# A change to a kernel

A Trainium2 kernel in raw Bass. Each change is traced through the code before it is run; then its result is given, and at the end why.

## The inputs

From the reference program:

~~~python
D_MODEL = 2048
BATCH = 1
SEQ = 256
DEPTH = 1
CHUNK = 64
Q_BLOCK = 128
HEAD_DIM = 128
SB_HEADS = 8
DN_HEADS = 8
SB_WIDTH = SB_HEADS * HEAD_DIM
DN_WIDTH = DN_HEADS * HEAD_DIM
MIX_WIDTH = SB_WIDTH + DN_WIDTH
SHORT_CONV = 4
FFN_CONV = 3
D_FF = 5632
IN_COLS = 3 * SB_WIDTH + 4 * DN_WIDTH + 2 * DN_HEADS
EPS = 1e-6
kernel_name = "sb_gdn_hybrid_convffn_block"
_drawn_inputs = setup_inputs
def setup_inputs(seed: int = 0) -> dict:
    key = jax.random.key(seed)
    ks = jax.random.split(key, 20)
    f32 = jnp.float32
    nrm = lambda k, shape, s: jax.random.normal(k, shape, f32) * s
    gain = lambda k, shape: 1.0 + 0.05 * jax.random.normal(k, shape, f32)
    dt = jnp.exp(jax.random.uniform(ks[5], (DEPTH, DN_HEADS), f32, math.log(1e-3), math.log(1e-1)))
    return {
        "x": jax.random.normal(ks[0], (BATCH, SEQ, D_MODEL), f32),
        "w_in": nrm(ks[1], (DEPTH, D_MODEL, IN_COLS), D_MODEL ** -0.5),
        "sb_out_gain": gain(ks[2], (DEPTH, HEAD_DIM)),
        "dn_conv_w": nrm(ks[3], (DEPTH, SHORT_CONV, 3 * DN_WIDTH), SHORT_CONV ** -0.5),
        "dn_a_log": jnp.log(jax.random.uniform(ks[4], (DEPTH, DN_HEADS), f32, 1.0, 16.0)),
        "dn_dt_bias": dt + jnp.log(-jnp.expm1(-dt)),
        "dn_out_gain": gain(ks[6], (DEPTH, HEAD_DIM)),
        "w_out": nrm(ks[7], (DEPTH, MIX_WIDTH, D_MODEL), MIX_WIDTH ** -0.5),
        "ln_mix_pre": gain(ks[8], (DEPTH, D_MODEL)),
        "ln_mix_post": gain(ks[9], (DEPTH, D_MODEL)),
        "w_up": nrm(ks[10], (DEPTH, D_MODEL, 2 * D_FF), D_MODEL ** -0.5),
        "ffn_conv_w": nrm(ks[11], (DEPTH, FFN_CONV, 2 * D_FF), FFN_CONV ** -0.5),
        "ffn_conv_b": nrm(ks[12], (DEPTH, 2 * D_FF), 0.01),
        "w_down": nrm(ks[13], (DEPTH, D_FF, D_MODEL), D_FF ** -0.5),
        "ln_ffn_pre": gain(ks[14], (DEPTH, D_MODEL)),
        "ln_ffn_post": gain(ks[15], (DEPTH, D_MODEL)),
    }
def setup_inputs(seed=0):
    import zlib
    import numpy as np
    out = dict(_drawn_inputs(seed))
    spreads = {}
    factors = {'dn_out_gain': 2.669, 'ffn_conv_b': 7.09}
    for name, (base, spread) in spreads.items():
        noise = np.random.default_rng([zlib.crc32(name.encode()), seed]).standard_normal(out[name].shape)
        drawn = base * np.exp(spread * noise) if base else spread * noise
        out[name] = __import__('jax').numpy.asarray(drawn.astype(out[name].dtype))
    for name, factor in factors.items():
        out[name] = (out[name] * factor).astype(out[name].dtype)
    return out
~~~

## The kernel

This version passes the check below. Parts that the changes do not touch are left out, as marked.

~~~python
from contextlib import ExitStack
import numpy as np
import concourse.bass as bass
from concourse import mybir
P = 128
T = 256
D = 2048
KT = D // P
DFF = 5632
FT = DFF // P
HEADS = 8
NJ = T // P
EPS = 1e-6
QSCALE = float(P) ** -0.5
# ... lines 15 to 19 left out
RING = 8
AHEAD = 6
BATCHES = 2
BH = HEADS // BATCHES
IN_GROUPS = 14
# ... lines 25 to 32 left out
DOWN_CHUNKS = 2 * HALF_CHUNKS
CHUNKS = IN_CHUNKS + OUT_CHUNKS + UP_CHUNKS + DOWN_CHUNKS
LEVELS = 7
# ... lines 36 to 51 stand in the diff
    f32 = mybir.dt.float32
    f32r = mybir.dt.float32r
    ALU = mybir.AluOpType
    ACT = mybir.ActivationFunctionType
    ctx = ExitStack()
    with ctx:
# ... lines 58 to 66 left out
        ident = sb("ident", [P, P])
        ones = sb("ones", [P, P])
        gains = sb("gains", [P, 4, KT])
        hgains = sb("hgains", [P, 2])
# ... lines 71 to 80 left out
        base = (nc.sbuf_base + 63) // 64 * 64
        xhl = nc.alloc_sbuf_tensor_at("xhl", [P, KT, 2, T], f32r, offset=base)
# ... lines 83 to 86 left out
        arena = nc.alloc_sbuf_tensor_at("arena", [P, room], f32, offset=base)
        act = nc.alloc_sbuf_tensor_at("ffn_act", [P, FT, 2, T], f32r, offset=base)
        used = [0]
        def cut(n):
            a = used[0]
            used[0] += n
            assert used[0] <= room, (used[0], room)
            return arena[:, a:a + n]
        proj = cut(56 * T).rearrange("p (n t) -> p n t", t=T)
        tmat = cut(UNITS * P).rearrange("p (u n) -> p u n", n=P)
        tmatT = cut(UNITS * P).rearrange("p (u n) -> p u n", n=P)
        ltri = cut(UNITS * P).rearrange("p (u n) -> p u n", n=P)
        qa = cut(UNITS * P).rearrange("p (u n) -> p u n", n=P)
        kb = cut(2 * T).rearrange("p (b t) -> p b t", t=T)
        dm = cut(2 * T).rearrange("p (b t) -> p b t", t=T)
        lmask = cut(LEVELS * P).rearrange("p (l n) -> p l n", n=P)
        xb = cut(2 * 4 * P).rearrange("p (b u n) -> p b u n", b=2, n=P)
# ... lines 104 to 109 stand in the diff
        squ = full
        small = xb[0:8, :, :, :].rearrange("p b u n -> p (b u n)").rearrange("p (r t) -> p r t", t=T)
        small2 = bb[0:8, :, :, :].rearrange("p b u n -> p (b u n)").rearrange("p (r t) -> p r t", t=T)
        conv = proj[:, 52:56, :]
        mixo = arena[:, 0:KT * T].rearrange("p (n t) -> p n t", t=T)
# ... lines 115 to 122 left out
        ps = [ctx.enter_context(nc.psum_tensor(f"bank{i}", [P, 512], f32)) for i in range(8)]
# ... lines 124 to 128 left out
        bank_free = sem("bank_free")
# ... lines 130 to 134 left out
        def s(name):
            if name not in T_:
                T_[name] = sem(name)
            return T_[name]
        sums = [0]
        def square_sum(pool, step, src, k, buf, slot):
            if k == 0:
                if sums[0]:
                    pool.wait_ge(s("ss_mm"), sums[0])
                ins = pool.tensor_tensor(ssum[:, :], src[:, k, :], src[:, k, :], ALU.mult)
                sums[0] += 1
            else:
                step(pool.tensor_tensor(buf[:, slot, :], src[:, k, :], src[:, k, :], ALU.mult))
                ins = pool.tensor_tensor(ssum[:, :], ssum[:, :], buf[:, slot, :], ALU.add)
            if k == KT - 1:
# ... lines 150 to 162 stand in the diff
            b, r = divmod(i, 4)
            t0 = 8 * (r // 2) + BH * b + 2 * (r % 2)
            return proj[:, t0:t0 + 2, :]
        def eg(h):
            return tmat[:, h % BH, :]
        def flat(v):
# ... lines 169 to 207 stand in the diff
        @block.sync
        def _(sp):
            for q in range(NX):
# ... lines 211 to 223 left out
        def _(pool):
            n = [0]
            def step(ins):
                n[0] += 1
                ins.then_inc(s("pool_step"), 1)
                pool.wait_ge(s("pool_step"), n[0])
            pool.memset(ones[:, :], 1.0).then_inc(const_ready, 1)
            step(pool.memset(ident[:, :], 0.0))
            pool.affine_select(out=ident[:, :], in_=ident[:, :], compare_op=ALU.not_equal, fill=1.0, base=0,
                               pattern=[[-1, P]], channel_multiplier=1).then_inc(const_ready, 1)
# ... lines 234 to 239 stand in the diff
                m = lmask[:, lv, :].rearrange("p (a b r) -> p a b r", b=2, r=w)
                step(pool.memset(lmask[:, lv, :], 1.0))
                step(pool.affine_select(out=m, in_=m, compare_op=ALU.is_ge, fill=0.0, base=-1,
                                        pattern=[[0, na], [1, 2], [0, w]], channel_multiplier=0))
                step(pool.affine_select(out=m, in_=m, compare_op=ALU.is_ge, fill=0.0, base=0,
                                        pattern=[[-2 * w, na], [0, 2], [0, w]], channel_multiplier=1))
                pool.affine_select(out=m, in_=m, compare_op=ALU.is_ge, fill=0.0, base=w - 1,
                                   pattern=[[2 * w, na], [0, 2], [0, w]], channel_multiplier=-1
# ... lines 248 to 252 left out
            for b in range(BATCHES):
                for i in range(4 * b, 4 * b + 4):
# ... lines 255 to 262 left out
                    pool.tensor_tensor(l2_squares(i).rearrange("p (a t) -> p a t", t=T), l2_pair(i), l2_pair(i),
                                       ALU.mult).then_inc(s("qk_sq"), 1)
                for h in range(BH * b, BH * b + BH):
                    pool.wait_ge(s("dexp"), h + 1)
                    d = dm[:, h % 2, :].rearrange("p (j c) -> p j c", j=2)
                    pool.affine_select(out=d, in_=d, compare_op=ALU.is_ge, fill=0.0, base=0,
                                       pattern=[[0, 2], [1, P]], channel_multiplier=-1).then_inc(s("dmask"), 1)
            pool.wait_ge(bank_free, 4 + 4 * (8 + HEADS // GROUP))
            for h in range(HEADS):
                pool.tensor_scalar(proj[:, 32 + h, :], proj[:, 32 + h, :], QSCALE, 0.0, ALU.mult, ALU.add
                                   ).then_inc(s("sbq"), 1)
            pool.wait_ge(s("dn_done"), 1)
            step(pool.memset(xb[:, 0, 0, :], -1.0))
# ... lines 276 to 294 stand in the diff
            for k in range(KT):
                pool.wait_ge(s("h_tile"), k + 1)
                square_sum(pool, step, res, k, squ[:, 0:2, :], k % 2)
# ... lines 298 to 303 left out
            with pool.Fori(0, UP_STEPS) as i:
                for q in range(GROUP):
                    pool.wait_ge(s("act_hi"), i * 4 + (q + 1))
                    pool.tensor_tensor(act[:, bass.ds(i * 4 + q, 1), 1, :].rearrange("p a t -> p (a t)"),
                                       prod[:, q % 2, :],
                                       act[:, bass.ds(i * 4 + q, 1), 0, :].rearrange("p a t -> p (a t)").bitcast(f32),
                                       ALU.subtract).then_inc(s("act_lo"), 1)
# ... lines 311 to 314 left out
        def _(act_e):
# ... lines 316 to 353 left out
            def follow(place):
                while at[0] < place:
                    at[0] += 1
                    p = at[0]
                    g, r = divmod(p, 16)
                    if p < 16 * IN_GROUPS:
                        split(g, AHEAD + r)
                    if (p - 13) % 16 < GROUP and 13 <= p < 16 * IN_GROUPS + 1:
                        group_halves((p - 13) // 16, (p - 13) % 16)
                    if r == 10 and 1 <= g <= 8:
                        t0 = GROUP_TILE[g - 1]
                        if g % 4:
                            act_e.wait_ge(s("conv_done"), 4 * (g - 1 - (g - 1) // 4) + 4)
                            src = conv[:, :, :]
                        else:
                            act_e.wait_ge(bank_free, 4 * g + 4)
                            src = proj[:, t0:t0 + 4, :]
                        nc.scalar.activation(proj[:, t0:t0 + 4, :], src, ACT.Silu).then_inc(s("silu_done"), 1)
            follow(0)
            n = [0]
            def step(ins):
                n[0] += 1
                ins.then_inc(s("act_step"), 1)
                act_e.wait_ge(s("act_step"), n[0])
            act_e.wait_ge(s("ba_done"), 1)
            nc.scalar.activation(small[:, 0, :], ps[4][0:8, 0:T], ACT.Exp, scale=-1.0).then_inc(s("eb"), 1)
# ... lines 380 to 382 left out
            nc.scalar.activation(gate[:, 2:3], gate[:, 0:1], ACT.Exp).then_inc(s("ga"), 1)
            nc.scalar.activation(small2[:, 0, :], small[:, 3, :], ACT.Ln, bias=1.0).then_inc(s("ga"), 1)
            follow(4)
            act_e.wait_ge(s("gc_ready"), 2)
            nc.scalar.activation(small2[:, 1, :], rows[:, 1, :], ACT.Exp).then_inc(s("eg_row"), 1)
            nc.scalar.activation(rows[:, 3, 0:P], rows[:, 1, 0:P], ACT.Exp, scale=-1.0, bias=rows[:, 1, P - 1:P]
# ... lines 389 to 399 stand in the diff
                    nc.scalar.activation(dm[:, h % 2, :], dm[:, h % 2, :], ACT.Exp).then_inc(s("dexp"), 1)
                    nc.scalar.activation(eg(h), ps[4 + h % 2][:, T + P:2 * T], ACT.Exp).then_inc(s("eg_ready"), 1)
                for i in range(2 * LEVELS * b, 2 * LEVELS * (b + 1)):
                    follow(PLACE["x", i] + 1)
# ... lines 404 to 406 left out
                    nc.scalar.activation(xb[:, i % 2, :, :], ps[4][:, :] if i % 2 == 0 else ps[5][:, :], ACT.Copy
                                         ).then_inc(s("x_sb"), 1)
                follow(PLACE["w", b] + 1)
                act_e.wait_ge(s("w_mm"), b + 1)
                nc.scalar.activation(neg_w, ps[5][:, :], ACT.Copy, scale=-1.0).then_inc(s("w_sb"), 1)
# ... lines 412 to 460 stand in the diff
                act_e.wait_ge(s(inv), 1)
                nc.scalar.activation(rstd[:, :], vrow[:, :], ACT.Sqrt).then_inc(s(rs), 1)
            for k in range(KT):
                act_e.wait_ge(s("hn_f"), k + 1)
                nc.scalar.activation(xhl[:, k, 0, :], full[:, k, :], ACT.Copy).then_inc(s("hn_hi"), 1)
# ... lines 466 to 471 left out
            def act_hi(i, q):
                act_e.wait_ge(s("prod_ready"), i * 4 + (q + 5))
                nc.scalar.activation(act[:, bass.ds(i * 4 + q, 1), 0, :].rearrange("p a t -> p (a t)"),
                                     prod[:, q % 2, :], ACT.Copy).then_inc(s("act_hi"), 1)
# ... lines 476 to 515 left out
        def _(dve):
            V = nc.vector
            n = [0]
            def step(ins):
                n[0] += 1
                ins.then_inc(s("dve_step"), 1)
                dve.wait_ge(s("dve_step"), n[0])
# ... lines 523 to 562 left out
            def follow(place):
                while at[0] < place:
                    at[0] += 1
                    p = at[0]
                    g, r = divmod(p, 16)
                    if p < 16 * IN_GROUPS:
                        split(g, AHEAD + r)
                    if (p - 13) % 16 < GROUP and 13 <= p < 16 * IN_GROUPS + 1:
                        g_, j = divmod(p - 13, 16)
                        if g_ == IN_GROUPS - 1 and j == 0:
                            dve.wait_ge(s("silu_done"), 8)
                        added(4 * g_ + j, j, j, proj[:, GROUP_TILE[g_] + j, :])
                    if r in (1, 3, 5, 7) and 1 <= g <= 7 and g != 4:
                        conv_tile(g - 1, r // 2)
# ... lines 577 to 584 left out
            for j in range(NJ):
                V.tensor_tensor_scan(rows[:, 1, j * P:(j + 1) * P], small[:, 2, 0:P], small[:, 1, j * P:(j + 1) * P],
                                     0.0, ALU.mult, ALU.add).then_inc(s("gc_ready"), 1)
            dve.wait_ge(s("eg_row"), 1)
            V.tensor_tensor(rows[:, 2, :], rows[:, 0, :], small2[:, 1, :], ALU.mult).then_inc(s("bg_row"), 1)
            follow(11)
# ... lines 591 to 606 stand in the diff
                    follow(PLACE["bc", h] + 1)
                    dve.wait_ge(s("bc_mm"), h + 1)
# ... lines 609 to 612 left out
                    for j in range(NJ):
                        ins = V.tensor_scalar(dm[:, b, j * P:(j + 1) * P], ps[4 + b][:, T + j * P:T + (j + 1) * P],
                                              cols[:, j, h:h + 1], 0.0, ALU.subtract, ALU.min)
                    ins.then_inc(s("ddiff"), 1)
# ... lines 617 to 651 left out
                for i in range(i0, i0 + 2 * LEVELS):
# ... lines 653 to 655 left out
                    for t_, bank in ((tmat, 6), (tmatT, 7)):
# ... lines 657 to 659 left out
                        ins = V.tensor_tensor(v, v, ps[bank][:, :], ALU.subtract)
                    ins.then_inc(s("t_ready"), 1)
                    if i + 3 < i0 + 2 * LEVELS:
                        level_b(i + 3)
                follow(PLACE["u", batch] + 1)
                dve.wait_ge(s("u_mm"), batch + 1)
                V.tensor_copy(v_new[0], ps[4][:, :]).then_inc(s("v0_sb"), 1)
# ... lines 667 to 701 stand in the diff
                for j in range(GROUP):
                    if j:
                        split(g, AHEAD + 12 + j)
                    dve.wait_ge(half_ready, g * 4 + (j + 1))
                    V.tensor_tensor(mixo[:, bass.ds(g * 4 + (j - 4 * IN_GROUPS), 1), :].rearrange("p a t -> p (a t)"),
                                    ps[j][:, 0:T], halfs[j % 4], ALU.add).then_inc(bank_free, 1)
                    dve.wait_ge(bank_free, g * 4 + (j + 5))
                    V.memset(mark[:, 0:1], 0.0).then_inc(s("mixo_tile"), 1)
            def inverse(idx, name, bank):
                dve.wait_ge(s("ss_mm"), idx)
                step(V.tensor_scalar(vrow[:, :], ps[bank][:, 0:T], 1.0 / D, EPS, ALU.mult, ALU.add))
                V.reciprocal(vrow[:, :], vrow[:, :]).then_inc(s(name), 1)
# ... lines 714 to 800 left out
        def _(pe):
# ... lines 802 to 824 left out
            for k in range(KT):
                last = M(ps[5][0:8, 0:T], wba[:, k, 8:16], full[:, k, :], start=(k == 0), stop=(k == KT - 1))
# ... lines 827 to 829 left out
            def follow(place):
                while at[0] < min(place, 16 * IN_GROUPS):
                    g, r = divmod(at[0], 16)
                    at[0] += 1
                    tile_piece(g, r)
            def x_mm(i):
# ... lines 836 to 841 left out
                    pe.wait_ge(s("x_sb"), i - 1)
                for u in range(4):
# ... lines 844 to 849 stand in the diff
            for n_, (r, j) in enumerate(((1, 0), (1, 1), (0, 0), (0, 1), (2, 1), (3, 0))):
# ... lines 851 to 868 stand in the diff
                    follow(PLACE["bc", h])
                    pe.wait_ge(s("l2_done"), 4 * b_ + 4)
# ... lines 871 to 873 left out
                    M(ps[4 + b][:, :], sel[:, h, :], rows[:, 0:2, :].rearrange("p r t -> p (r t)"),
                      start=True, stop=True).then_inc(s("bc_mm"), 1)
                    follow(PLACE["a", h])
                    pe.wait_ge(s("kb_ready"), h + 1)
# ... lines 878 to 884 stand in the diff
                        last = M(ps[6 + b][:, j * T + P:(j + 1) * T], proj[:, 8 + h, cs], proj[:, h, cs],
                                 start=True, stop=True)
                    last.then_inc(s("a_mm"), 1)
                    follow(PLACE["tok", h])
                    pe.wait_ge(s("qd_ready"), h + 1)
                    pe.wait_ge(s("silu_done"), 4 * b_ + 3)
                    for x_, t_ in ((0, 16 + h), (1, 8 + h)):
                        for j in range(NJ):
                            last = nc.tensor.transpose(ps[6 + b][:, (2 * x_ + j) * P:(2 * x_ + j + 1) * P],
                                                       proj[:, t_, j * P:(j + 1) * P], ident[:, :])
                    last.then_inc(s("tok_mm"), 1)
                follow(PLACE["x", i0])
                pe.wait_ge(s("t_init"), b_ + 1)
                pe.wait_ge(s("tok_sb"), BH * (b_ + 1))
# ... lines 899 to 921 left out
                for i, h in enumerate(heads):
                    c = slice(i * P, (i + 1) * P)
                    last = M(ps[5][:, c], proj[:, 8 + h, P:T], tmatT[:, 2 * i + 1, :], start=True, stop=True)
                last.then_inc(s("w_mm"), 1)
                follow(PLACE["s", b_])
                pe.wait_ge(s("v0_sb"), b_ + 1)
                for i, h in enumerate(heads):
                    c = slice(i * P, (i + 1) * P)
                    last = M(ps[6][:, c], proj[:, 8 + h, 0:P], v_new[0][:, c], start=True, stop=True)
                last.then_inc(s("s_mm"), 1)
                follow(PLACE["v1", b_])
                pe.wait_ge(s("w_sb"), b_ + 1)
                pe.wait_ge(s("s_sb"), b_ + 1)
                for i, h in enumerate(heads):
                    c = slice(i * P, (i + 1) * P)
                    M(ps[7][:, c], tmatT[:, 2 * i + 1, :], proj[:, 16 + h, P:T], start=True, stop=False)
                    last = M(ps[7][:, c], neg_w[:, c], state[:, c], start=False, stop=True)
                last.then_inc(s("v1_mm"), 1)
                follow(PLACE["o", BH * b_])
                pe.wait_ge(s("v1_sb"), b_ + 1)
                for i, h in enumerate(heads):
# ... lines 943 to 1000 stand in the diff
                pe.wait_ge(s("ss_ready"), i + 1)
                M(ps[4][:, 0:T], ones[:, :], ssum[:, :], start=True, stop=True
# ... lines 1003 to 1009 left out
            def down_chunk(c, k, slot, first, lastc, hf):
                for j in range(DOWN_TILES):
# ... lines 1012 to 1014 left out
                    if first and (hf or j < 4):
                        pe.wait_ge(bank_free, (DC + j + 1) if hf == 0 else (DC + j + 5))
# ... lines 1017 to 1081 left out
~~~

## The check

Each version is built for the chip and then run in the instruction-level simulator with its race detector on. The run must end, and the outputs must be finite and agree with the reference within bounds. A version can fail by a data race, a semaphore race, a deadlock, NaN or inf, wrong values, a read of memory that it has not written, or a refusal by the build. The simulator fills memory that was never written with NaN and refuses most reads of bytes that still belong to an earlier tile. The race detector takes semaphore waits and drains, with what follows from them, as order. Queue order serves between TensorE's matmuls and transposes, except in the row-tile case below; on another engine it does not order a compute instruction's write after an earlier compute instruction's read, whatever the distance. It also counts as data races, when nothing orders them, two engines on one PSUM bank and 32-partition quadrant, reads included; two matmuls from different row tiles of one tiling mode into one bank and quadrant; and two Pool instructions in which different Q7 cores both read or both write the same 16 partitions, the cores being counted from each operand's start partition. A wait on an engine's compute instruction covers its earlier compute instructions. Most reads of SBUF or PSUM bytes last written under another tensor's name are refused, padding included.

## Change 1, to the kernel above

~~~diff
--- before.py
+++ after.py
@@ -36,16 +36,20 @@
 UNITS = BH * NJ
 GROUP_TILE = [8 * r + BH * b for b in range(BATCHES) for r in range(4)] + [32 + 4 * g for g in range(6)]
 PLACE = {}
-for _b, (_l2, _hd, _inv, _rec) in enumerate(((46, 56, 75, 113), (134, 143, 162, 200))):
+for _b, _l2 in enumerate((50, 131)):
+    _hd, _inv, _rec = _l2 + 9, _l2 + 23, _l2 + 57
     for _i in range(4):
-        PLACE["l2", 4 * _b + _i] = _l2 + 2 * _i
-        for _n, _name in enumerate(("bc", "a", "tok")):
-            PLACE[_name, BH * _b + _i] = _hd + 4 * _i + 2 * _n
+        PLACE["l2", 4 * _b + _i] = _l2 + _i
+        PLACE["l2b", 4 * _b + _i] = _l2 + 5 + _i
+        for _n, _name in ((0, "bc"), (2, "a"), (3, "tok")):
+            PLACE[_name, BH * _b + _i] = _hd + 3 * _i + _n
         PLACE["o", BH * _b + _i] = _rec + 9 + 2 * _i
-        PLACE["norm", BH * _b + _i] = _rec + 12 + 2 * _i
+        PLACE["norm", BH * _b + _i] = _rec + 11 + 2 * _i
+    for _i in range(2):
+        PLACE["normb", 2 * _b + _i] = _rec + 20 + 2 * _i
     for _i in range(2 * LEVELS):
-        PLACE["x", 2 * LEVELS * _b + _i] = _inv + 5 * _i // 2
-        PLACE["y", 2 * LEVELS * _b + _i] = _inv + 5 * _i // 2 + 4
+        PLACE["x", 2 * LEVELS * _b + _i] = _inv + 9 * _i // 4
+        PLACE["y", 2 * LEVELS * _b + _i] = _inv + 9 * _i // 4 + 3
     for _name, _n in (("u", 0), ("w", 1), ("s", 3), ("v1", 6)):
         PLACE[_name, _b] = _rec + _n
 def hybrid_block_kernel(nc, x, wts, w_ba, norm_gains, head_gains, dn_conv, dn_gate, ffn_cw, ffn_cb, out):
@@ -104,6 +108,8 @@
         bb = cut(2 * 4 * P).rearrange("p (b u n) -> p b u n", b=2, n=P)
         rows = cut(4 * T)[0:8, :].rearrange("p (r t) -> p r t", t=T)
         sel = cut(4 * T)[0:8, :].rearrange("p (h m) -> p h m", m=P)
+        nrow = cut(T)[0:8, :]
+        esel = cut(8 * 8).rearrange("p (h m) -> p h m", m=8)
         osb = cut(4 * T).rearrange("p (b n) -> p b n", n=T)
         a0 = 56 * T
         full = arena[:, a0:a0 + KT * T].rearrange("p (k t) -> p k t", t=T)
@@ -150,13 +156,11 @@
                 ins.then_inc(s("ss_ready"), 1)
             else:
                 step(ins)
-        spb = arena[:, a0:a0 + 8 * 512].rearrange("p (b n) -> p b n", n=512)
-        AB = [spb[:, i, 0:384] for i in (0, 1)]
-        SP = [spb[:, i, 0:384] for i in (2, 3)]
-        AT = [spb[:, i, 0:384] for i in (4, 5)]
-        VT = [spb[:, i, 0:256] for i in (6, 7)]
-        def l2b(i):
-            return ltri[:, 4 * (i % 2):4 * (i % 2) + 4, :].rearrange("p u n -> p (u n)")
+        spb = arena[:, a0:a0 + 4 * 1024].rearrange("p (b n) -> p b n", n=1024)
+        SP = [spb[:, i, 0:384] for i in range(4)]
+        AT = [spb[:, i, 384:768] for i in range(4)]
+        VT = [spb[:, i, 768:1024] for i in range(4)]
+        ZB = [ps[4], ps[5], ps[6], ps[3]]
         def l2_squares(i):
             return qa[:, 4 * (i % 2):4 * (i % 2) + 4, :].rearrange("p u n -> p (u n)")
         def l2_pair(i):
@@ -169,39 +173,8 @@
             return v.rearrange("p u n -> p (u n)")
         neg_w, state = flat(tmat[:, 0:4, :]), flat(tmat[:, 4:8, :])
         v_new = [flat(ltri[:, 0:4, :]), flat(ltri[:, 4:8, :])]
-        def l2_apply(dve, i):
-            dve.wait_ge(s("l2_rstd"), i + 1)
-            nc.vector.tensor_tensor(l2_pair(i), l2_pair(i), l2b(i).rearrange("p (a t) -> p a t", t=T), ALU.mult
-                                    ).then_inc(s("l2_done"), 1)
-        def head_norm_inv(dve, h, name, bank):
-            dve.wait_ge(s(f"{name}_mm"), h + 1)
-            b = osb[:, 2 + h % 2, :]
-            nc.vector.tensor_scalar(b, ps[bank + h % 2][:, 0:T] if name == "on" else ps[4 + h % 2][:, 0:T],
-                                    1.0 / P, EPS, ALU.mult, ALU.add).then_inc(s(f"{name}_v"), 1)
-            dve.wait_ge(s(f"{name}_v"), h + 1)
-            nc.vector.reciprocal(b, b).then_inc(s(f"{name}_inv"), 1)
-        def dn_gate_out(dve, h):
-            V = nc.vector
-            dve.wait_ge(s("on_rstd"), h + 1)
-            V.scalar_tensor_tensor(proj[:, h, :], proj[:, h, :], hgains[:, 1:2], osb[:, 2 + h % 2, :],
-                                   ALU.mult, ALU.mult).then_inc(s("mixd_n"), 1)
-            dve.wait_ge(s("mixd_n"), h + 1)
-            V.tensor_tensor(proj[:, h, :], proj[:, h, :], proj[:, 24 + h, :], ALU.mult).then_inc(s("mixd_f"), 1)
-        def sb_out(dve, h):
-            V = nc.vector
-            dve.wait_ge(s("son_rstd"), h + 1)
-            V.scalar_tensor_tensor(proj[:, 32 + h, :], proj[:, 32 + h, :], hgains[:, 0:1], osb[:, 2 + h % 2, :],
-                                   ALU.mult, ALU.mult).then_inc(s("mixs_f"), 1)
-            dve.wait_ge(s("mixs_hi"), h + 1)
-            V.tensor_tensor(xhl[:, h, 1, :], proj[:, 32 + h, :], xhl[:, h, 0, :].bitcast(f32), ALU.subtract
-                            ).then_inc(s("mix_lo"), 1)
-        def norm_mm(pe, h, follow):
-            follow(PLACE["norm", h])
-            pe.wait_ge(s("o_sq"), h + 1)
-            if h >= 2:
-                pe.wait_ge(s("on_v"), h - 1)
-            nc.tensor.matmul(ps[6 + h % 2][:, 0:T], ones[:, :], osb[:, h % 2, :], start=True, stop=True
-                             ).then_inc(s("on_mm"), 1)
+        def flat_t(v):
+            return v.rearrange("p n t -> p (n t)")
         block = ctx.enter_context(nc.Block())
         x_v = x
         NX = 4
@@ -234,6 +207,9 @@
             step(pool.memset(sel[:, :, :], 1.0))
             pool.affine_select(out=sel[:, :, :], in_=sel[:, :, :], compare_op=ALU.is_equal, fill=0.0, base=0,
                                pattern=[[-1, HEADS], [0, P]], channel_multiplier=1).then_inc(s("sel_ready"), 1)
+            step(pool.memset(esel[:, :, :], 1.0))
+            pool.affine_select(out=esel[:, :, :], in_=esel[:, :, :], compare_op=ALU.is_equal, fill=0.0, base=0,
+                               pattern=[[-1, 8], [1, 8]], channel_multiplier=0).then_inc(s("sel_ready"), 1)
             for lv in range(LEVELS):
                 w = 1 << lv
                 na = P // (2 * w)
@@ -276,19 +252,21 @@
             pool.memset(xb[:, 0, 1, :], -1.0).then_inc(s("tri_ready"), 1)
             pool.affine_select(out=xb[:, 0, 0, :], in_=xb[:, 0, 0, :], compare_op=ALU.is_ge, fill=0.0, base=0,
                                pattern=[[-1, P]], channel_multiplier=1).then_inc(s("tri_ready"), 1)
-            for h in range(HEADS):
-                pool.wait_ge(s("sp_ready"), h + 1)
-                for lot in (0, 2 * P):
-                    v = SP[h % 2][:, lot:lot + P]
-                    ins = pool.affine_select(out=v, in_=v, compare_op=ALU.is_ge, fill=0.0, base=-1,
-                                             pattern=[[1, P]], channel_multiplier=-1)
-                ins.then_inc(s("sp_mask"), 1)
-                pool.wait_ge(s("att_exp"), h + 1)
-                for lot in (0, 2 * P):
-                    v = AT[h % 2][:, lot:lot + P]
-                    ins = pool.affine_select(out=v, in_=v, compare_op=ALU.is_ge, fill=0.0, base=-1,
-                                             pattern=[[1, P]], channel_multiplier=-1)
-                ins.then_inc(s("att_mask"), 1)
+            for t in range(HEADS + 2):
+                if t < HEADS:
+                    pool.wait_ge(s("sp_ready"), t + 1)
+                    for lot in (0, 2 * P):
+                        v = SP[t % 4][:, lot:lot + P]
+                        ins = pool.affine_select(out=v, in_=v, compare_op=ALU.is_ge, fill=0.0, base=-1,
+                                                 pattern=[[1, P]], channel_multiplier=-1)
+                    ins.then_inc(s("sp_mask"), 1)
+                if t >= 2:
+                    pool.wait_ge(s("att_exp"), t - 1)
+                    for lot in (0, 2 * P):
+                        v = AT[(t - 2) % 4][:, lot:lot + P]
+                        ins = pool.affine_select(out=v, in_=v, compare_op=ALU.is_ge, fill=0.0, base=-1,
+                                                 pattern=[[1, P]], channel_multiplier=-1)
+                    ins.then_inc(s("att_mask"), 1)
             for k in range(KT):
                 pool.wait_ge(s("mixo_tile"), k + 1)
                 square_sum(pool, step, mixo, k, squ[:, 0:2, :], k % 2)
@@ -389,11 +367,9 @@
                                  ).then_inc(s("ke_row"), 1)
             for b in range(BATCHES):
                 heads = range(BH * b, BH * b + BH)
-                for i in range(4 * b, 4 * b + 4):
-                    follow(PLACE["l2", i] + 1)
-                    act_e.wait_ge(s("l2_inv"), i + 1)
-                    nc.scalar.activation(l2b(i), l2b(i), ACT.Sqrt, scale=(QSCALE * QSCALE if i % 4 < 2 else 1.0)
-                                         ).then_inc(s("l2_rstd"), 1)
+                follow(PLACE["l2", 4 * b + 3] + 2)
+                act_e.wait_ge(s("l2_inv"), b + 1)
+                nc.scalar.activation(nrow, nrow, ACT.Sqrt).then_inc(s("l2_rstd"), 1)
                 for h in heads:
                     follow(PLACE["bc", h] + 1)
                     act_e.wait_ge(s("ddiff"), h + 1)
@@ -412,49 +388,46 @@
                 follow(PLACE["s", b] + 1)
                 act_e.wait_ge(s("s_mm"), b + 1)
                 nc.scalar.activation(state, ps[6][:, :], ACT.Copy).then_inc(s("s_sb"), 1)
-                for h in list(heads) + [None]:
-                    if h is not None:
-                        follow(PLACE["o", h] + 1)
-                        act_e.wait_ge(s("o_mm"), h + 1)
-                        nc.scalar.activation(proj[:, h, :], ps[4 + h % 2][:, 0:T], ACT.Copy).then_inc(s("o_sb"), 1)
-                        if h >= 2:
-                            act_e.wait_ge(s("on_mm"), h - 1)
-                        nc.scalar.activation(osb[:, h % 2, :], ps[4 + h % 2][:, 0:T], ACT.Square).then_inc(s("o_sq"), 1)
                 for h in heads:
-                    follow(PLACE["norm", h] + 1)
-                    act_e.wait_ge(s("on_inv"), h + 1)
-                    nc.scalar.activation(osb[:, 2 + h % 2, :], osb[:, 2 + h % 2, :], ACT.Sqrt).then_inc(s("on_rstd"), 1)
+                    follow(PLACE["o", h] + 1)
+                    act_e.wait_ge(s("o_mm"), h + 1)
+                    if h >= 4:
+                        act_e.wait_ge(s("on_mm"), h - 3)
+                    nc.scalar.activation(osb[:, h % 4, :], ps[4 + h % 2][:, 0:T], ACT.Square).then_inc(s("o_sq"), 1)
+                    nc.scalar.activation(proj[:, h, :], ps[4 + h % 2][:, 0:T], ACT.Copy).then_inc(s("o_sb"), 1)
+                follow(PLACE["norm", BH * b + 3] + 2)
+                act_e.wait_ge(s("on_inv"), b + 1)
+                nc.scalar.activation(nrow, nrow, ACT.Sqrt).then_inc(s("on_rstd"), 1)
             follow(16 * IN_GROUPS + 1)
-            act_e.wait_ge(s("mixd_f"), HEADS)
+            act_e.wait_ge(s("mixd_f"), HEADS // 2)
             act_e.wait_ge(piece_used, 4 * IN_CHUNKS + RING)
             nc.scalar.activation(xhl[:, HEADS:2 * HEADS, 0, :], proj[:, 0:HEADS, :], ACT.Copy).then_inc(s("mixd_hi"), 1)
-            for h in range(HEADS + 1):
-                if h < HEADS:
-                    act_e.wait_ge(s("z_mm"), h + 1)
-                    if h >= 2:
-                        act_e.wait_ge(s("sp_ready"), h - 1)
-                    step(nc.scalar.activation(AB[h % 2], ps[4 + h % 2][:, 0:384], ACT.Abs))
-                    step(nc.scalar.activation(AB[h % 2], AB[h % 2], ACT.Exp, scale=-1.0))
-                    nc.scalar.activation(AB[h % 2], AB[h % 2], ACT.Ln, bias=1.0).then_inc(s("ln_ready"), 1)
-                if h >= 1:
-                    g = h - 1
+            for t in range(HEADS + 3):
+                if t < HEADS:
+                    act_e.wait_ge(s("z_mm"), t + 1)
+                    if t >= 4:
+                        act_e.wait_ge(s("c_mm"), t - 3)
+                    step(nc.scalar.activation(SP[t % 4], ZB[t % 4][:, 0:384], ACT.Abs))
+                    step(nc.scalar.activation(SP[t % 4], SP[t % 4], ACT.Exp, scale=-1.0))
+                    nc.scalar.activation(SP[t % 4], SP[t % 4], ACT.Ln, bias=1.0).then_inc(s("ln_ready"), 1)
+                if 2 <= t < HEADS + 2:
+                    g = t - 2
                     act_e.wait_ge(s("c_mm"), g + 1)
-                    if g >= 2:
-                        act_e.wait_ge(s("av_mm"), g - 1)
-                    nc.scalar.activation(AT[g % 2], ps[4 + g % 2][:, 0:384], ACT.Exp).then_inc(s("att_exp"), 1)
-            for h in range(HEADS + 1):
-                if h < HEADS:
-                    act_e.wait_ge(s("so_sb"), h + 1)
-                    if h >= 2:
-                        act_e.wait_ge(s("son_mm"), h - 1)
-                    nc.scalar.activation(osb[:, h % 2, :], proj[:, 32 + h, :], ACT.Square).then_inc(s("so_sq"), 1)
-                if h:
-                    g = h - 1
-                    act_e.wait_ge(s("son_inv"), g + 1)
-                    nc.scalar.activation(osb[:, 2 + g % 2, :], osb[:, 2 + g % 2, :], ACT.Sqrt
-                                         ).then_inc(s("son_rstd"), 1)
-                    act_e.wait_ge(s("mixs_f"), g + 1)
-                    nc.scalar.activation(xhl[:, g, 0, :], proj[:, 32 + g, :], ACT.Copy).then_inc(s("mixs_hi"), 1)
+                    if g >= 4:
+                        act_e.wait_ge(s("av_mm"), g - 3)
+                    nc.scalar.activation(AT[g % 4], ZB[g % 4][:, 0:384], ACT.Exp).then_inc(s("att_exp"), 1)
+                if t >= 3:
+                    g = t - 3
+                    act_e.wait_ge(s("av_mm"), g + 1)
+                    if g >= 4:
+                        act_e.wait_ge(s("son_mm"), g - 3)
+                    nc.scalar.activation(osb[:, g % 4, :], ps[g % 2][:, 0:T], ACT.Square).then_inc(s("so_sq"), 1)
+            act_e.wait_ge(s("son_inv"), 1)
+            nc.scalar.activation(nrow, nrow, ACT.Sqrt).then_inc(s("son_rstd"), 1)
+            for i in range(HEADS // 2):
+                act_e.wait_ge(s("mixs_f"), i + 1)
+                nc.scalar.activation(xhl[:, 2 * i:2 * i + 2, 0, :], proj[:, 32 + 2 * i:34 + 2 * i, :], ACT.Copy
+                                     ).then_inc(s("mixs_hi"), 1)
             with act_e.Fori(IN_GROUPS, IN_GROUPS + OUT_GROUPS) as g:
                 slots(g, 0, 17)
             for stage, (inv, rs) in enumerate((("m_inv", "m_rstd"), ("h_inv", "h_rstd"))):
@@ -591,16 +564,16 @@
             dve.wait_ge(s("cols_mm"), 1)
             V.tensor_copy(cols[:, :, :].rearrange("p r h -> p (r h)"), ps[6][:, 0:48]).then_inc(s("cols_sb"), 1)
             for batch in range(BATCHES):
+                follow(PLACE["l2", 4 * batch + 3] + 1)
+                dve.wait_ge(s("l2_mm"), 4 * batch + 4)
+                step(V.tensor_scalar(nrow, ps[4][0:8, 0:T], EPS, None, ALU.add))
+                V.reciprocal(nrow, nrow).then_inc(s("l2_inv"), 1)
                 for i in range(4 * batch, 4 * batch + 4):
-                    follow(PLACE["l2", i] + 1)
-                    dve.wait_ge(s("l2_mm"), i + 1)
-                    if i >= 2:
-                        dve.wait_ge(s("l2_done"), i - 1)
-                    step(V.tensor_scalar(l2b(i), ps[4 + i % 2][:, :], EPS, None, ALU.add))
-                    V.reciprocal(l2b(i), l2b(i)).then_inc(s("l2_inv"), 1)
-                    if i % 4:
-                        l2_apply(dve, i - 1)
-                l2_apply(dve, 4 * batch + 3)
+                    follow(PLACE["l2b", i] + 1)
+                    dve.wait_ge(s("l2_bc"), i + 1)
+                    V.scalar_tensor_tensor(l2_pair(i), l2_pair(i), QSCALE if i % 4 < 2 else 1.0,
+                                           ps[4 + i % 2][:, :].rearrange("p (a t) -> p a t", t=T), ALU.mult, ALU.mult
+                                           ).then_inc(s("l2_done"), 1)
                 for h in range(BH * batch, BH * batch + BH):
                     b = h % 2
                     u = 2 * (h % BH)
@@ -667,35 +640,51 @@
                 follow(PLACE["v1", batch] + 1)
                 dve.wait_ge(s("v1_mm"), batch + 1)
                 V.tensor_copy(v_new[1], ps[7][:, :]).then_inc(s("v1_sb"), 1)
-                for h in range(BH * batch, BH * batch + BH):
-                    follow(PLACE["norm", h] + 1)
-                    head_norm_inv(dve, h, "on", 6)
-                    if h % BH:
-                        dn_gate_out(dve, h - 1)
-                dn_gate_out(dve, BH * batch + BH - 1)
+                follow(PLACE["norm", BH * batch + BH - 1] + 1)
+                dve.wait_ge(s("on_mm"), BH * (batch + 1))
+                step(V.tensor_scalar(nrow, ps[6][0:8, 0:T], 1.0 / P, EPS, ALU.mult, ALU.add))
+                V.reciprocal(nrow, nrow).then_inc(s("on_inv"), 1)
+                for i in range(2 * batch, 2 * batch + 2):
+                    follow(PLACE["normb", i] + 1)
+                    dve.wait_ge(s("on_bc"), i + 1)
+                    dve.wait_ge(s("o_sb"), 2 * i + 2)
+                    o = flat_t(proj[:, 2 * i:2 * i + 2, :])
+                    V.scalar_tensor_tensor(o, o, hgains[:, 1:2], ps[6 + i % 2][:, :], ALU.mult, ALU.mult
+                                           ).then_inc(s("mixd_n"), 1)
+                    dve.wait_ge(s("mixd_n"), i + 1)
+                    V.tensor_tensor(o, o, flat_t(proj[:, 24 + 2 * i:26 + 2 * i, :]), ALU.mult).then_inc(s("mixd_f"), 1)
             follow(16 * IN_GROUPS + 1)
             V.memset(mark[:, 0:1], 0.0).then_inc(s("dn_done"), 1)
             dve.wait_ge(s("mixd_hi"), 1)
             V.tensor_tensor(xhl[:, HEADS:2 * HEADS, 1, :], proj[:, 0:HEADS, :],
                             xhl[:, HEADS:2 * HEADS, 0, :].bitcast(f32), ALU.subtract).then_inc(s("mix_lo"), 1)
-            for h in range(HEADS + 1):
-                if h < HEADS:
-                    b = h % 2
-                    dve.wait_ge(s("ln_ready"), h + 1)
-                    if h >= 2:
-                        dve.wait_ge(s("c_mm"), h - 1)
-                    V.scalar_tensor_tensor(SP[b], ps[4 + b][:, 0:384], 0.0, AB[b], ALU.max, ALU.add
+            for t in range(HEADS + 3):
+                if t < HEADS:
+                    dve.wait_ge(s("vt_mm"), t + 1)
+                    if t >= 4:
+                        dve.wait_ge(s("av_mm"), t - 3)
+                    V.tensor_copy(VT[t % 4], ps[7][:, t % 2 * T:(t % 2 + 1) * T]).then_inc(s("vt_sb"), 1)
+                    dve.wait_ge(s("ln_ready"), t + 1)
+                    V.scalar_tensor_tensor(SP[t % 4], ZB[t % 4][:, 0:384], 0.0, SP[t % 4], ALU.max, ALU.add
                                            ).then_inc(s("sp_ready"), 1)
-                    dve.wait_ge(s("vt_mm"), h + 1)
-                    V.tensor_copy(VT[b], ps[6][:, 0:T]).then_inc(s("vt_sb"), 1)
-                if h:
-                    dve.wait_ge(s("av_mm"), h)
-                    V.tensor_copy(proj[:, 32 + h - 1, :], ps[7][:, 0:T]).then_inc(s("so_sb"), 1)
-            for h in range(HEADS):
-                head_norm_inv(dve, h, "son", 6)
-                if h:
-                    sb_out(dve, h - 1)
-            sb_out(dve, HEADS - 1)
+                if t >= 3:
+                    g = t - 3
+                    dve.wait_ge(s("av_mm"), g + 1)
+                    V.tensor_copy(proj[:, 32 + g, :], ps[g % 2][:, 0:T]).then_inc(s("so_sb"), 1)
+            dve.wait_ge(s("son_mm"), HEADS)
+            step(V.tensor_scalar(nrow, ps[2][0:8, 0:T], 1.0 / P, EPS, ALU.mult, ALU.add))
+            V.reciprocal(nrow, nrow).then_inc(s("son_inv"), 1)
+            for i in range(HEADS // 2 + 1):
+                if i < HEADS // 2:
+                    dve.wait_ge(s("son_bc"), i + 1)
+                    dve.wait_ge(s("so_sb"), HEADS)
+                    o = flat_t(proj[:, 32 + 2 * i:34 + 2 * i, :])
+                    V.scalar_tensor_tensor(o, o, hgains[:, 0:1], ps[4 + i][:, :], ALU.mult, ALU.mult
+                                           ).then_inc(s("mixs_f"), 1)
+                if i:
+                    dve.wait_ge(s("mixs_hi"), i)
+                    V.tensor_tensor(xhl[:, 2 * i - 2:2 * i, 1, :], proj[:, 30 + 2 * i:32 + 2 * i, :],
+                                    xhl[:, 2 * i - 2:2 * i, 0, :].bitcast(f32), ALU.subtract).then_inc(s("mix_lo"), 1)
             with dve.Fori(IN_GROUPS, IN_GROUPS + OUT_GROUPS) as g:
                 for r in range(13):
                     split(g, AHEAD + r)
@@ -844,6 +833,11 @@
                     last = M(ps[4 + g][:, u * P:(u + 1) * P], bb[:, g, u, :], tmat[:, 4 * g + u, :],
                              start=True, stop=True)
                 last.then_inc(s("x_mm"), 1)
+            def norm_mm(h):
+                follow(PLACE["norm", h])
+                pe.wait_ge(s("o_sq"), h + 1)
+                M(ps[6][0:8, 0:T], esel[:, h, :], osb[:, h % 4, :], start=(h % BH == 0), stop=(h % BH == BH - 1)
+                  ).then_inc(s("on_mm"), 1)
             follow(10)
             pe.wait_ge(s("bg_row"), 1)
             pe.wait_ge(s("ke_row"), 1)
@@ -851,18 +845,28 @@
                 last = nc.tensor.transpose(ps[6][:, 8 * n_:8 * n_ + 8], rows[:, r, j * P:(j + 1) * P], ident[0:8, 0:8])
             last.then_inc(s("cols_mm"), 1)
             pe.wait_ge(s("ga"), 2)
-            pe.wait_ge(s("sel_ready"), 1)
+            pe.wait_ge(s("sel_ready"), 2)
             for b_ in range(BATCHES):
                 heads = range(BH * b_, BH * b_ + BH)
                 i0 = 2 * LEVELS * b_
                 for i in range(4 * b_, 4 * b_ + 4):
                     follow(PLACE["l2", i])
                     pe.wait_ge(s("qk_sq"), i + 1)
-                    if i >= 2:
-                        pe.wait_ge(s("l2_inv"), i - 1)
                     if b_:
-                        pe.wait_ge(s("o_sq"), BH)
-                    M(ps[4 + i % 2][:, :], ones[:, :], l2_squares(i), start=True, stop=True).then_inc(s("l2_mm"), 1)
+                        pe.wait_ge(s("o_sb"), BH)
+                    for a in range(2):
+                        last = M(ps[4][0:8, 0:T], esel[:, 2 * (i % 4) + a, :], l2_squares(i)[:, a * T:(a + 1) * T],
+                                 start=(i % 4 == 0 and a == 0), stop=(i % 4 == 3 and a == 1))
+                    last.then_inc(s("l2_mm"), 1)
+                for i in range(4 * b_, 4 * b_ + 4):
+                    follow(PLACE["l2b", i])
+                    pe.wait_ge(s("l2_rstd"), b_ + 1)
+                    if i % 4 >= 2:
+                        pe.wait_ge(s("l2_done"), i - 1)
+                    for a in range(2):
+                        last = M(ps[4 + i % 2][:, a * T:(a + 1) * T], sel[:, 2 * (i % 4) + a, :], nrow,
+                                 start=True, stop=True)
+                    last.then_inc(s("l2_bc"), 1)
                 pe.wait_ge(s("cols_sb"), 1)
                 for h in heads:
                     b = h % 2
@@ -878,7 +882,7 @@
                     if h >= 2:
                         pe.wait_ge(s("tok_sb"), h - 1)
                     if b_:
-                        pe.wait_ge(s("on_v"), BH)
+                        pe.wait_ge(s("mixd_n"), BH // 2)
                     for j in range(NJ):
                         cs = slice(j * P, (j + 1) * P)
                         M(ps[6 + b][:, j * T:j * T + P], proj[:, 8 + h, cs], kb[:, b, cs], start=True, stop=True)
@@ -943,58 +947,73 @@
                     c = slice(i * P, (i + 1) * P)
                     follow(PLACE["o", h])
                     if i >= 2:
-                        pe.wait_ge(s("o_sq"), h - 1)
+                        pe.wait_ge(s("o_sb"), h - 1)
                     bank = ps[4 + h % 2]
                     M(bank[:, 0:P], v_new[0][:, c], qa[:, 2 * i, :], start=True, stop=True)
                     M(bank[:, P:T], state[:, c], proj[:, h, P:T], start=True, stop=False)
                     M(bank[:, P:T], v_new[1][:, c], qa[:, 2 * i + 1, :], start=False, stop=True
                       ).then_inc(s("o_mm"), 1)
                     if i:
-                        norm_mm(pe, h - 1, follow)
-                norm_mm(pe, BH * b_ + BH - 1, follow)
+                        norm_mm(h - 1)
+                norm_mm(BH * b_ + BH - 1)
+                for i in range(2 * b_, 2 * b_ + 2):
+                    follow(PLACE["normb", i])
+                    pe.wait_ge(s("on_rstd"), b_ + 1)
+                    for a in range(2):
+                        last = M(ps[6 + i % 2][:, a * T:(a + 1) * T], sel[:, 2 * i + a, :], nrow, start=True, stop=True)
+                    last.then_inc(s("on_bc"), 1)
             follow(16 * IN_GROUPS)
             pe.wait_ge(s("x_sb"), 4 * LEVELS)
             pe.wait_ge(s("sbq"), HEADS)
             pe.wait_ge(s("dn_done"), 1)
             pe.wait_ge(s("tri_ready"), 2)
-            for h in range(HEADS + 1):
-                if h < HEADS:
-                    b = h % 2
-                    if h >= 2:
-                        pe.wait_ge(s("att_exp"), h - 1)
-                    M(ps[4 + b][:, 0:T], proj[:, 40 + h, 0:P], proj[:, 32 + h, :], start=True, stop=False,
+            pe.wait_ge(bank_free, 4 * IN_GROUPS + 4)
+            for t in range(HEADS + 4):
+                if t < HEADS:
+                    zb = ZB[t % 4]
+                    if t >= 4:
+                        pe.wait_ge(s("att_exp"), t - 3)
+                    M(zb[:, 0:T], proj[:, 40 + t, 0:P], proj[:, 32 + t, :], start=True, stop=False,
                       skip_group_check=True)
-                    M(ps[4 + b][:, T:T + P], proj[:, 40 + h, P:T], proj[:, 32 + h, P:T], start=False, stop=True,
+                    M(zb[:, T:T + P], proj[:, 40 + t, P:T], proj[:, 32 + t, P:T], start=False, stop=True,
                       skip_group_check=True).then_inc(s("z_mm"), 1)
-                    if h:
-                        pe.wait_ge(s("vt_sb"), h)
+                    if t >= 2:
+                        pe.wait_ge(s("vt_sb"), t - 1)
                     for j in range(NJ):
-                        last = nc.tensor.transpose(ps[6][:, j * P:(j + 1) * P], proj[:, 48 + h, j * P:(j + 1) * P],
-                                                   ident[:, :])
+                        last = nc.tensor.transpose(ps[7][:, t % 2 * T + j * P:t % 2 * T + (j + 1) * P],
+                                                   proj[:, 48 + t, j * P:(j + 1) * P], ident[:, :])
                     last.then_inc(s("vt_mm"), 1)
-                if h:
-                    g = h - 1
-                    b = g % 2
+                if 2 <= t < HEADS + 2:
+                    g = t - 2
+                    zb = ZB[g % 4]
                     pe.wait_ge(s("sp_mask"), g + 1)
                     tri, neg1 = xb[:, 0, 0, :], xb[:, 0, 1, :]
-                    M(ps[4 + b][:, 0:T], tri, SP[b][:, 0:T], start=False, stop=False, skip_group_check=True)
-                    M(ps[4 + b][:, P:T], neg1, SP[b][:, T:T + P], start=False, stop=False, skip_group_check=True)
-                    M(ps[4 + b][:, T:T + P], tri, SP[b][:, T:T + P], start=False, stop=True, skip_group_check=True
+                    M(zb[:, 0:T], tri, SP[g % 4][:, 0:T], start=False, stop=False, skip_group_check=True)
+                    M(zb[:, P:T], neg1, SP[g % 4][:, T:T + P], start=False, stop=False, skip_group_check=True)
+                    M(zb[:, T:T + P], tri, SP[g % 4][:, T:T + P], start=False, stop=True, skip_group_check=True
                       ).then_inc(s("c_mm"), 1)
+                if 3 <= t < HEADS + 3:
+                    g = t - 3
                     pe.wait_ge(s("att_mask"), g + 1)
                     pe.wait_ge(s("vt_sb"), g + 1)
-                    if g:
-                        pe.wait_ge(s("so_sb"), g)
-                    M(ps[7][:, 0:P], VT[b][:, 0:P], AT[b][:, 0:P], start=True, stop=True)
-                    M(ps[7][:, P:T], VT[b][:, 0:P], AT[b][:, P:T], start=True, stop=False)
-                    M(ps[7][:, P:T], VT[b][:, P:T], AT[b][:, T:T + P], start=False, stop=True
-                      ).then_inc(s("av_mm"), 1)
-            for h in range(HEADS):
-                pe.wait_ge(s("so_sq"), h + 1)
-                if h >= 2:
-                    pe.wait_ge(s("son_v"), h - 1)
-                M(ps[4 + h % 2][:, 0:T], ones[:, :], osb[:, h % 2, :], start=True, stop=True).then_inc(s("son_mm"), 1)
-            pe.wait_ge(s("mix_lo"), HEADS + 1)
+                    if g >= 2:
+                        pe.wait_ge(s("so_sb"), g - 1)
+                        pe.wait_ge(s("so_sq"), g - 1)
+                    ob, v, at_ = ps[g % 2], VT[g % 4], AT[g % 4]
+                    M(ob[:, 0:P], v[:, 0:P], at_[:, 0:P], start=True, stop=True)
+                    M(ob[:, P:T], v[:, 0:P], at_[:, P:T], start=True, stop=False)
+                    M(ob[:, P:T], v[:, P:T], at_[:, T:T + P], start=False, stop=True).then_inc(s("av_mm"), 1)
+                if t >= 4:
+                    g = t - 4
+                    pe.wait_ge(s("so_sq"), g + 1)
+                    M(ps[2][0:8, 0:T], esel[:, g, :], osb[:, g % 4, :], start=(g == 0), stop=(g == HEADS - 1)
+                      ).then_inc(s("son_mm"), 1)
+            for i in range(HEADS // 2):
+                pe.wait_ge(s("son_rstd"), 1)
+                for a in range(2):
+                    last = M(ps[4 + i][:, a * T:(a + 1) * T], sel[:, 2 * i + a, :], nrow, start=True, stop=True)
+                last.then_inc(s("son_bc"), 1)
+            pe.wait_ge(s("mix_lo"), HEADS // 2 + 1)
             with pe.Fori(IN_GROUPS, IN_GROUPS + OUT_GROUPS) as g:
                 group(g)
             for i in range(2):
~~~

### Trace

1. Hunks in order.
- PLACE: new places, plus "l2b" and "normb".
- Arena: adds `nrow` (8 partitions, 256 floats) and `esel` (64 floats).
- Buffers: `spb` becomes 4 slots of 1024 holding SP, AT and VT. `ZB` is banks 4, 5, 6, 3. AB, `l2b` and the helpers go.
- Pool: builds `esel` (sel_ready reaches 2). The mask loop is skewed by 2.
- ACT: one Sqrt over `nrow` per norm in each batch. Attention is skewed with 4 slots. mixs_hi comes in pairs.
- DVE: batched inverse into `nrow`, pairwise scaling from PSUM, skewed attention.
- PE: `esel` sums go to ps[4], ps[6] and ps[2] rows 0:8. `sel` broadcasts are added. V transposes go to alternate halves of ps[7], AV to ps[0] and ps[1].

2. Places. Batch 0: l2 50..53, l2b 55..58, bc 59, 62, 65, 68, a 61..70, tok 62..71, x from 73, last y 73+29+3 = 105, u 107, w 108, s 110, v1 113, o 116..122, norm 118..124, normb 127 and 129. Batch 1 starts at l2 131 and ends with normb 210, below 224. The sequence does not go backwards on PE. ACT follows to 55 before l2_inv, DVE to 54 before l2_mm, and PE reaches 55 before l2_rstd, so no cycle shows in the printed lines.

3. Arena. 14336 + 4096 + 512 + 512 + 896 + 1024 + 1024 + 1024 + 1024 + 256 + 64 + 1024 = 25792 floats. `room` is in left-out lines, so the total cannot be compared. Growth is 1280 bytes per partition. `spb` spans 4096 floats from a0, exactly tmat, tmatT, ltri and qa, so it does not reach the masks or xb.

4. Does `esel` select properly? Its affine value is -h + m with is_equal and no partition term, so column m = h is ones in every partition. `M(ps[4][0:8, 0:T], esel[:, 2 * (i % 4) + a, :], ...)` puts each sum in its row and adds zeros to the others. start is set only at i%4 = 0, a = 0, so the bank's bits clear once and the other seven matmuls accumulate. For "on", rows of the other batch hold 0, and EPS keeps the reciprocal finite. Pool's memset of esel has a step wait before the select. PE waits `sel_ready` 2 before the first use.

5. nrow reuse. DVE writes it, ACT takes the root after l2_inv, and PE reads it after l2_rstd. DVE's next write follows its wait on the last `l2_bc`. The "on" writes follow likewise, and batch 1's l2 write comes after on_bc 2. For "son", DVE has waited for on_bc 4. The chain carries ACT's write too. QSCALE is now a multiplier after the root, equal to the earlier root of QSCALE squared.

6. Banks 4 to 7 in the recurrence. l2b i=0 overwrites bank 4 after l2_rstd, hence after DVE's read; i=2 and i=3 wait l2_done i-1. Batch 1 waits o_sb 4, and ACT's Square precedes the Copy carrying o_sb, so both reads are covered. norm_mm writes bank 6 after s_sb; normb writes bank 7 after v1_sb. The next a matmuls wait mixd_n 2, covering both broadcast reads. osb slot h%4 is rewritten at h = 4 after on_mm 1. These close.

7. Attention enters banks 0 to 3. `pe.wait_ge(bank_free, 4 * IN_GROUPS + 4)` is 60. The DVE loop's wait of g*4+(j+5) right after its increment shows an offset of 4, so 60 means all 56 tiles were evacuated. Banks 0, 1, 2 and 3 are free.

8. SP, AT and ZB. At t = 4 ACT waits c_mm 1 before rewriting SP[0]; PE waits att_exp 1 before rewriting bank 4. Bank 4 is touched by z_mm, ACT, DVE (after ln_ready), then PE after sp_mask, then ACT after c_mm. One engine at a time holds each bank. AT[0] at g = 4 waits av_mm 1; VT[0] at t = 4 waits av_mm 1.

9. AV banks. At g = 0, PE writes ps[0] and signals av_mm 1. ACT then reads `ps[g % 2][:, 0:T]` for Square after av_mm g+1, and DVE reads the same range with tensor_copy after av_mm g+1. Does anything order these two reads? ACT waits av_mm and, for g >= 4, son_mm; it does not wait so_sb. DVE does not wait so_sq before its copy. Both read bank 0, all four quadrants, so the rule counting two engines on one bank and quadrant, reads included, is met at t = 3. Before this change, Square read proj after so_sb, so that order was removed. This is an unordered pair of PSUM reads.

10. Bank 7. PE at t = 0 transposes into ps[7][:, 0:256] and signals vt_mm 1. DVE waits vt_mm 1 and copies that half. PE at t = 1 has no vt_sb wait, since `if t >= 2: pe.wait_ge(s("vt_sb"), t - 1)` skips it, nor a ZB wait, and transposes into ps[7][:, 256:512]. Is there another path from the copy of VT[0] to that write? The t = 0 and t = 1 trips of PE contain no sp_mask or att_mask wait, so none. At t = 2 the wait is vt_sb 1, leaving the copy of t = 1 from columns 256:512 unordered against writes to 0:256. At t = 7 it is vt_sb 6, leaving the seventh copy open. The halves are disjoint in bytes but share one 2 KiB bank and all quadrants. The Trainium skill's PSUM page says a collision does not need the same bytes, only the same bank and quadrant. The earlier `if h: pe.wait_ge(s("vt_sb"), h)` had closed exactly this.

11. Remaining places. ps[2] accumulates rows with start only at g = 0, and DVE reads after son_mm 8. son_bc i writes banks 4..7 after son_rstd; ACT's att_exp reads preceded its Sqrt, and DVE's reads of bank 7 preceded son_inv. mix_lo totals 1 + 4 = 5, matching `HEADS // 2 + 1`. mixd_f totals 4. No deadlock is visible: PE at t needs sp_mask t-1, which Pool gives on trip t-2, before its att_exp wait of that trip.

12. Weighing. The bank 7 conflict of PE transposes with DVE copies starts at t = 0/1. Nothing orders the pair on any schedule, and it comes before the ACT and DVE double read of bank 0 at t = 3. Both are of the same kind. Values would be arithmetically right, and no earlier build refusal is seen in the printed lines. The forecast is a data race on a PSUM bank.

Verdict before the run: it fails with a data race (chance of passing: 4 in 100).

### Result

The version failed with a data race.

~~~text
PsumBankConflict: PSUM bank conflict (core 0): DVE READ(bank7) and the earlier PE WRITE(bank7) both use PSUM bank 7, partitions 0-31, and nothing orders them: the earlier instruction is PE instruction #2343 and engine DVE is only synchronized with PE instructions through #2339.
Prior Instruction I-7815 :  PE Matmult out=[dt.float32@bank7_set+384:[[512, 128], [1, 128]]] in=[dt.float32@ident_set:[[128, 128], [1, 128]], dt.float32@arena_52_set+12672:[[26510, 128], [1, 128]]] start_tensor_calc=True stop_tensor_calc=True is_transpose=True tile_size=(128, 128) tile_position=(0, 0)  update:S[vt_mm]++1
Current Instruction I-3685 : DVE TensorCopy wait:S[vt_mm]>=1 out=[dt.float32@arena_52_set+15104:[[26510, 128], [1, 256]]] in=[dt.float32@bank7_set:[[512, 128], [1, 256]]]  update:S[vt_sb]++1
~~~

## Trying a fix

Step 10 found it: PE instruction #2343 transposes into bank 7 at byte 384, unordered with DVE's I-3685 copy, synchronized only through #2339. Each transpose must wait for the preceding `vt_sb`. Step 9's double read of banks 0 and 1 is mended by making Square wait `so_sb`.

~~~diff
--- before.py
+++ after.py
@@ -419,5 +419,5 @@
                 if t >= 3:
                     g = t - 3
-                    act_e.wait_ge(s("av_mm"), g + 1)
+                    act_e.wait_ge(s("so_sb"), g + 1)
                     if g >= 4:
                         act_e.wait_ge(s("son_mm"), g - 3)
@@ -978,6 +978,6 @@
                     M(zb[:, T:T + P], proj[:, 40 + t, P:T], proj[:, 32 + t, P:T], start=False, stop=True,
                       skip_group_check=True).then_inc(s("z_mm"), 1)
-                    if t >= 2:
-                        pe.wait_ge(s("vt_sb"), t - 1)
+                    if t:
+                        pe.wait_ge(s("vt_sb"), t)
                     for j in range(NJ):
                         last = nc.tensor.transpose(ps[7][:, t % 2 * T + j * P:t % 2 * T + (j + 1) * P],
~~~

Trip t's transposes now follow copy t, which DVE makes on trip t - 1. Square follows the copy of its own bank, and PE still awaits both readers before reuse. The new waits need only `ln_ready` and `av_mm` counts that come earlier, so no cycle appears. The printed row stride 26510 exceeds the 25792 floats cut. Wrong values or a race in left-out lines, hidden behind this stop, remain the main risk. Chance of passing: 85 in 100.

The patched version passed the check.

The run confirms the two edits together, not on a chip; neither was tested alone, and no message named the double read. The patch cures the fault, giving up overlap of a copy with the next transposes; bank 7's alternate halves remain. The cause's "at byte 384" is false: `+384` counts fp32 elements, so byte 1536. The forecast's "need only `ln_ready` and `av_mm`" is false: `dve.wait_ge(s("vt_mm"), t + 1)` also precedes each copy.

## Why change 1 failed

The check's text decides: two engines on one PSUM bank and quadrant race when nothing orders them, whatever the columns. Before the change, `if h: pe.wait_ge(s("vt_sb"), h)` kept the engines apart.

A chip can be harmed: the Trainium skill's PSUM page measured a TensorE write overlapping a VectorE read, even at disjoint columns, as `PSUM_COLLISION`; colliding readers mostly get wrong data, in fewer elements for smaller footprints. This kernel's overlap on a chip was not run.

The trace in hindsight. Step 10 decided it.

Step 3 left `room` open; the message's arena row of 26510 floats holds its sum of 25792. Step 7 rests partly on left-out lines for the early `bank_free` increments, inferring the offset of 4 from the printed wait. The failing run settled neither deadlock nor values; the patched version's pass shows that it ends with right values.

Step 9's second fault, ACT's Square and DVE's copy both reading `ps[g % 2]` after `av_mm`, is in the failing code but no message names it. The patched version does not have it: Square waits `so_sb` g + 1 before it reads the bank, and PE still waits for `so_sb` and `so_sq` before it writes that bank again.

To carry over. When a change splits one PSUM bank into alternating halves and relaxes the wait for the reader by one trip, check each write against every read that the wait leaves open, from the first trip pair on, by bank and quadrant, not by column. When a read is moved from SBUF to PSUM, look for another engine that touches the same bank and quadrant with nothing ordering the two, such as a reader released by the same semaphore.
